# A change to a kernel

A Trainium2 kernel in raw Bass. Each change is traced through the code before it is run; then its result is given, and at the end why.

## The inputs

From the reference program:

~~~python
D_MODEL = 1024
BATCH = 1
SEQ = 256
DEPTH = 2
DEC_BATCH = 8
DEC_SEQ = 4
PAST_LEN = 2048
PAGE_SIZE = 128
N_MIXERS = 2
N_A_LAYERS = (DEPTH + 1) // 2
N_B_LAYERS = DEPTH // 2
CHUNK = 128
D_A = 2 * D_MODEL
N_GROUPS_A = 8
D_GROUP_A = D_A // N_GROUPS_A
D_B = D_MODEL
CONV_W = 3
PEER_HEADS = 8
N_KEYS = 128
N_EXPERTS = N_KEYS * N_KEYS
D_QUERY = 256
D_HALF = D_QUERY // 2
TOPK_HALF = 16
TOPK = 16
PEER_BLOCK = 256
EPS = 1e-6
kernel_name = "hybrid_gmlp_shortconv_peer_step"
_drawn_inputs = setup_inputs
def setup_inputs(seed: int = 0) -> dict:
    key = jax.random.key(seed)
    ks = jax.random.split(key, 20)
    f32 = jnp.float32
    nrm = lambda k, shape, scale: jax.random.normal(k, shape, f32) * scale
    return {
        "x_prompt": nrm(ks[0], (BATCH, SEQ, D_MODEL), 1.0),
        "x_sample": nrm(ks[1], (DEC_BATCH, DEC_SEQ, D_MODEL), 1.0),
        "state_conv": nrm(ks[2], (N_B_LAYERS, DEC_BATCH, CONV_W - 1, D_B), 0.5),
        "norm_mix": 1.0 + nrm(ks[3], (DEPTH, D_MODEL), 0.02),
        "norm_ffn": 1.0 + nrm(ks[4], (DEPTH, D_MODEL), 0.02),
        "norm_final": 1.0 + nrm(ks[5], (D_MODEL,), 0.02),
        "a_w_in": nrm(ks[6], (N_A_LAYERS, D_MODEL, 2 * D_A), D_MODEL ** -0.5),
        "a_ln_g": 1.0 + nrm(ks[7], (N_A_LAYERS, D_A), 0.02),
        "a_ln_b": nrm(ks[8], (N_A_LAYERS, D_A), 0.02),
        "a_w_s": nrm(ks[9], (N_A_LAYERS, N_GROUPS_A, CHUNK, CHUNK), CHUNK ** -0.5),
        "a_b_s": 1.0 + nrm(ks[10], (N_A_LAYERS, N_GROUPS_A, CHUNK), 0.02),
        "a_w_out": nrm(ks[11], (N_A_LAYERS, D_A, D_MODEL), D_A ** -0.5),
        "b_w_in": nrm(ks[12], (N_B_LAYERS, D_MODEL, 3 * D_B), D_MODEL ** -0.5),
        "b_conv_w": nrm(ks[13], (N_B_LAYERS, CONV_W, D_B), CONV_W ** -0.5),
        "b_w_out": nrm(ks[14], (N_B_LAYERS, D_B, D_MODEL), D_B ** -0.5),
        "peer_w_query": nrm(ks[15], (DEPTH, D_MODEL, PEER_HEADS * D_QUERY), D_MODEL ** -0.5),
        "peer_sub_keys": nrm(ks[16], (DEPTH, PEER_HEADS, 2, N_KEYS, D_HALF), D_HALF ** -0.5),
        "peer_expert_u": nrm(ks[17], (DEPTH, N_EXPERTS, D_MODEL), D_MODEL ** -0.5),
        "peer_expert_v": nrm(ks[18], (DEPTH, N_EXPERTS, D_MODEL), 0.5 * PEER_HEADS ** -0.5),
    }
def setup_inputs(seed=0):
    import zlib
    import numpy as np
    out = dict(_drawn_inputs(seed))
    spreads = {}
    factors = {'norm_ffn': 3.031, 'norm_final': 7.282, 'a_ln_g': 2.82, 'a_ln_b': 4.316}
    for name, (base, spread) in spreads.items():
        noise = np.random.default_rng([zlib.crc32(name.encode()), seed]).standard_normal(out[name].shape)
        drawn = base * np.exp(spread * noise) if base else spread * noise
        out[name] = __import__('jax').numpy.asarray(drawn.astype(out[name].dtype))
    for name, factor in factors.items():
        out[name] = (out[name] * factor).astype(out[name].dtype)
    return out
~~~

## The kernel

This version passes the check below. Parts that the changes do not touch are left out, as marked.

~~~python
from contextlib import ExitStack
import numpy as np
import concourse.bass as bass
from concourse import mybir
F32 = mybir.dt.float32
U32 = mybir.dt.uint32
ALU = mybir.AluOpType
ACT = mybir.ActivationFunctionType
AX_X = mybir.AxisListType.X
P = 128
D = 1024
KD = D // P
DA = 2 * D
KA = DA // P
LAYERS = 2
NT = 3
ROWS = [128, 128, 32]
COL = [0, 128, 256]
LCOL = [0, 0, 128]
TOK = 288
PASSES = [(0, (0,)), (0, (1, 2)), (1, (0,)), (1, (1, 2))]
WIDTH = [128, 160, 128, 160]
MAXW = max(WIDTH)
SB, SS = 8, 4
HEADS, NKEYS, TOPK = 8, 128, 16
HP = 2 * HEADS
EXPERTS = NKEYS * NKEYS
GROUPS = 8
EPS = 1e-6
FOLD = P // 32
FHEADS = HEADS // FOLD
NEG = -3.0e38
WCOLS = 256
WRING = 3
LAYER_CHUNKS = [
# ... lines 36 to 42 left out
CHUNKS = LAYER_CHUNKS[0] + LAYER_CHUNKS[1]
LAYER_CHUNK0 = [0, len(LAYER_CHUNKS[0])]
PASS_CHUNK0 = [sum(len(LAYER_CHUNKS[l]) for l, _ in PASSES[:n]) for n in range(len(PASSES) + 1)]
KEPT = [(1, 5, 9, 12, 14, 29, 30, 31), (0, 2, 4, 6, 8, 10, 13, 15, 18)]
LATE_B = 8
LATE_AT = {15: 8, 23: 12}
LATE_CHUNKS = {16 + b // 2: b // 2 - LATE_B // 2 for b in range(LATE_B, HP, 2)}
KEEP = len(KEPT[0])
GAIN_ROW, LN_ROW = {("mix", 0): 0, ("ffn", 0): 1, ("mix", 1): 2, ("ffn", 1): 3, ("final", 1): 4}, 5
RING = 7
DIAGS = 4
TILE_ITEMS = [HEADS * TOPK, HEADS * TOPK, FHEADS * TOPK]
ITEMS = [(l, t, i) for l in range(LAYERS) for t in range(NT) for i in range(TILE_ITEMS[t])]
ITEM0 = {(l, t): ITEMS.index((l, t, 0)) for l in range(LAYERS) for t in range(NT)}
LAST = {lt: n + TILE_ITEMS[lt[1]] - 1 for lt, n in ITEM0.items()}
# ... lines 58 to 61 left out
    def take(what, of):
        counts[what] += 1
        return of[(counts[what] - 1) % len(of)]
# ... lines 65 to 85 left out
HOME, USES = plan_homes()
def scores_of(l, t):
    if t == 2:
        return [(0, HP)]
    return ([(0, 2), (2, 2)] if (l, t) == (0, 0) else [(0, 4)]) + [(b, 4) for b in range(4, HP, 4)]
def scores_for(l, t, i):
    return [("s", l, t, b, n) for b, n in scores_of(l, t) if b <= 2 * i < b + n][0]
def calls_of(l, t):
    heads = HEADS if t < 2 else FHEADS
    return ([(0, 1), (1, 1)] if (l, t) == (0, 0) else [(0, 2)]) + [(i, 2) for i in range(2, heads, 2)]
def plan_scores():
    out, used, count = {}, [None, None], -1
    for l in range(LAYERS):
        for t in range(NT):
            for b, _ in scores_of(l, t):
                at = 2 * ((l, t, b) == (0, 0, 2))
                count += not at
                out[l, t, b] = count % 2, at, None if at else used[count % 2]
                used[count % 2] = (l, t, b // 2)
    return out
SCORES = plan_scores()
def scanned_before(l, t, first):
    return SCORES[l, t, first][2]
def mixer_steps(n):
    l, tiles = PASSES[n]
    mm = 4 / 2400.0
    blk, row = 1.14 * KD * WIDTH[n] * mm, KD * WCOLS * mm
    out = []
    def norm(which, behind):
        for t in tiles:
            out.append(("DVE", ("nstat", which, l, t), 0.3 if which == "ffn" else 1.5, [behind(t)]))
            out.append(("ACT", ("root", which, l, t), 1.6, [("nstat", which, l, t)]))
        for j in range(2):
            out.append(("PE", ("gb", which, l, tiles[0], j), 0.6, []))
            out.append(("DVE", ("napply", which, l, tiles[0], j), 0.7 * len(tiles),
                        [("gb", which, l, tiles[0], j), ("root", which, l, tiles[-1])]))
    def transposed(which):
        for t in tiles:
            for j in range(2):
                out.append(("PE", ("xT", l, which, t, j), 0.7, [("napply", which, l, tiles[0], j)]))
                out.append(("ACT", ("xT read", l, which, t, j), 0.6, [("xT", l, which, t, j)]))
    def quarter(which, q, behind):
        out.append(("PE", ("xT", 0, which, 0, q), 0.4, [behind]))
        out.append(("ACT", ("xT read", 0, which, 0, q), 0.5, [("xT", 0, which, 0, q)]))
# ... lines 130 to 138 left out
        x_read = ("xT read", l, "mix", tiles[-1], 1)
    if l == 0:
        for c in range(8):
            out.append(("PE", ("v", c, tiles[0]), row, [x_read]))
# ... lines 143 to 181 left out
        def late(first):
            for b in range(first, first + 4):
                out.append(("PE", ("q", 2, b), 1.14 * KD * P * mm, [("xT read", 1, "ffn", 0, 1)]))
                out.append(("ACT", ("q read", 2, b), 0.35, [("q", 2, b)]))
            out.append(("PE", ("s", 1, 0, first, 4), 0.7, [("q read", 2, first + 3)]))
            out.append(("ACT", ("s read", 1, 0, first, 4), 0.6,
                        [("s", 1, 0, first, 4), ("route", *scanned_before(1, 0, first), SCANNED)]))
# ... lines 189 to 206 left out
            out.append(("PE", ("out", l, c, h, tiles[0]), row, [gated]))
            if 2 in tiles:
                out.append(("PE", ("oq", l, c, h), 0.6, [gated]))
        out.append(("DVE", ("add", l, c, tiles[0]), 0.85, [("out", l, c, 1 - l, tiles[0])]))
# ... lines 211 to 228 left out
        out.append(("PE", ("q", n, b), blk, [("xT read", l, "ffn", tiles[-1], 1 if n else 3)]))
# ... lines 230 to 232 left out
                out.append(("PE", ("s", l, tiles[0], b0, count), 0.7, [("q read", n, b)]))
                scanned = scanned_before(l, tiles[0], b0)
                out.append(("ACT", ("s read", l, tiles[0], b0, count), 0.6,
                            [("s", l, tiles[0], b0, count)] + ([("route", *scanned, SCANNED)] if scanned else [])))
    if 2 in tiles:
        out.append(("PE", ("s", l, 2, 0, HP), 2.0, [("q read", n, HP - 1)]))
        out.append(("ACT", ("s read", l, 2, 0, HP), 0.6,
                    [("s", l, 2, 0, HP), ("route", *scanned_before(l, 2, 0), SCANNED)]))
    return out
PARTS = [0.45, 0.65, 0.65, 0.45, 0.65, 0.5, 0.4, 0.5, 0.5, 0.4, 0.5, 0.6, 0.7, 0.7, 1.0]
SCANNED, SCORED, PICKED = 4, 11, len(PARTS) - 1
def route_steps(l, t, i):
    n = dict(calls_of(l, t))[i]
    out = [("DVE", ("route", l, t, i, part), cost * n, [] if part else [("s read", *scores_for(l, t, i)[1:])])
           for part, cost in enumerate(PARTS)]
    return out + [("ACT", ("exp", l, t, i), 1.8, [("route", l, t, i, SCORED)]),
                  ("DVE", ("recip", l, t, i), 0.5, [("exp", l, t, i)])]
def final_steps(t):
    if t == 2:
        return [("ACT", ("x2q", 1, 2), 1.4, [("add", 1, 3, 2)]),
                ("PE", ("gq", 1, 2), 0.9, []),
                ("DVE", ("qstat", 1, 2), 1.0, [("vdone", 1, 2), ("x2q", 1, 2)]),
                ("PE", ("qsum", 1, 2), 0.2, [("qstat", 1, 2)]),
                ("ACT", ("qroot", 1, 2), 0.2, [("qsum", 1, 2)]),
                ("DVE", ("qapply", 1, 2), 0.7, [("gq", 1, 2), ("qroot", 1, 2)])]
    return [("DVE", ("nstat", "final", 1, t), 1.5, [("vdone", 1, t)]),
            ("ACT", ("root", "final", 1, t), 1.6, [("nstat", "final", 1, t)])] + [
        step for j in range(2) for step in (
            ("PE", ("gb", "final", 1, t, j), 0.9, []),
            ("DVE", ("napply", "final", 1, t, j), 0.7, [("gb", "final", 1, t, j), ("root", "final", 1, t)]))]
ENGINES = ("DVE", "ACT", "PE")
BANKS = 6
READ = {"xT": "xT read", "v": "v read", "u": "u read", "bch": "bch read", "q": "q read", "s": "s read",
        "mix": "gate", "out": "add", "vq": "vq read", "vf": "vf read", "oq": "oq read", "of": "add",
        "gb": "napply", "lnb": "lnrow", "gq": "qapply", "qsum": "qroot", "rr": "rscale"}
def group_of(k):
    if k[0] == "out":
        return (k[0], k[1], k[2], k[4])
    return ("vq", k[1] // 2) if k[0] == "vq" else k[:3] if k[0] == "oq" else k
def reader(group):
    if group[0] == "bch":
        _, n, b = group
        c, m = divmod(b // 2, 3)
        return (("bch read", n, b), ("conv z", n, c), ("conv gate", n, c))[m]
    return (READ[group[0]], *group[1:], *([2] if group[0] == "of" else []))
ROOM = {
# ... lines 279 to 285 left out
def due(k):
    return ITEM0[k[1], k[2]] + k[3] * TOPK - RING - 2
def plan_steps():
    early = [s for s in mixer_steps(1) if s[1][1:3] == ("mix", 0) or s[1][0].startswith("xT") and s[1][2] == "mix"]
    stats = [s for s in early if s[1][0] in ("nstat", "root")]
    first = mixer_steps(0)
# ... lines 292 to 294 left out
    at = [k for _, k, _, _ in ahead].index(("q read", 0, 6)) + 1
    ahead[at:at] = route_steps(0, 0, 0)
    at = [k for _, k, _, _ in ahead].index(("s read", 0, 0, 0, 2)) + 1
    ahead[at:at] = [s for s in stats if s[0] == "ACT"]
    at = [k for _, k, _, _ in ahead].index(("first norm",)) + 1
# ... lines 300 to 317 left out
    def ready(e, k, behind, p):
        slow = 2 if k[0] in ("v read", "vq read", "u read", "bch read", "q read", "gate", "conv z", "conv gate") else 1
        lag = {who: 0 if who == e else slow if who == "PE" else 1 for who in ENGINES}
        if any(b not in turn or turn[b] > p - (turn[b] >= 0) * lag[by.get(b, "DVE")] for b in behind):
            return False
        if e == "PE" and group_of(k) not in opened:
            was = opened[-BANKS]
            return turn.get(reader(was), 2 * len(ITEMS)) <= p
        return True
# ... lines 327 to 361 left out
    for k, at in turn.items():
# ... lines 363 to 365 left out
PLAN, TURN, TURNS = plan_steps()
TURNS = max(TURNS, len(ITEMS) + 2)
def planned(engine, kinds):
    return [k for p in range(-1, TURNS) for k in PLAN[engine].get(p, []) if k[0] in kinds]
ROOTS = [(k[1], k[2], k[3]) if k[0] == "nstat" else ("ln", 0, k[1]) for k in planned("DVE", ("nstat", "lnstat"))]
ROUTES = [k[1:4] for k in planned("DVE", ("route",)) if k[4] == PICKED]
EXPS = [h for k in planned("ACT", ("exp",)) for h in ((k[1], k[2], k[3] + j) for j in range(dict(calls_of(*k[1:3]))[k[3]]))]
FORM = {r: g for g, r in READ.items() if r not in ("gate", "add", "napply", "lnrow", "qapply", "rscale")}
PE_STEPS = tuple(READ)
def plan_groups():
    groups, last, place = {}, {}, 0
# ... lines 377 to 395 left out
    done = 0
# ... lines 397 to 402 left out
G = plan_groups()
QUARTERS = [(k[0][:2], *k[1:]) for k in planned("ACT", ("vq read", "oq read"))]
def plan_chunks():
    after, parts = [], 0
# ... lines 407 to 423 left out
CHUNK_AFTER = plan_chunks()
def trunk(nc, x_tok, w_chunks, rows, ln_gain, ln_bias, w_s, b_s, conv_w, conv_state, sub_keys,
          expert_uv, gains_c, ident_c, iota_c, fold_c, tril_c, smask_c, ws2_c,
          y_tok, v_rows, conv_prompt, conv_sample):
    with ExitStack() as ctx:
        def sb(name, shape, dt=F32):
            return ctx.enter_context(nc.sbuf_tensor(name, shape, dt))
        def sem(name):
            return ctx.enter_context(nc.semaphore(name))
        x = [sb(f"x{t}", [P, D]) for t in range(NT)]
        xn = [sb(f"xn{t}", [P, D]) for t in range(NT)]
        xT = sb("xT", [P, KD, MAXW])
        wring = sb("wring", [P, WRING, KD, WCOLS])
        kept = sb("kept", [P, KEEP, KD, WCOLS])
        uvring = sb("uvring", [P, RING, 2 * D])
        arena = sb("arena", [P, KA * MAXW + DA])
        keys = sb("keys", [P, HP, NKEYS])
# ... lines 441 to 445 left out
        ident = sb("ident", [P, P])
# ... lines 447 to 457 left out
        rstd = sb("rstd", [P, NT])
        msq = sb("msq", [P, NT])
        warm = sb("warm", [1, 1])
        msq4 = sb("msq4", [P, NT, 4])
        idx = [sb(f"idx{t}", [P, TILE_ITEMS[t]], U32) for t in range(NT)]
        gate = [sb(f"gate{t}", [P, TILE_ITEMS[t]]) for t in range(NT)]
        esum = [sb(f"esum{t}", [P, HEADS]) for t in range(NT)]
        erec = esum
        a_raw = sb("a_raw", [P, TOPK])
        a_gelu = sb("a_gelu", [P, TOPK])
        wgt = sb("wgt", [P, TOPK])
        diag = sb("diag", [P, DIAGS, 64])
        twin = sb("twin", [P, 64])
        turned = sb("turned", [P, 512])
        quarters = turned[:, :]
        x2q = keys[:, 0:2, :].rearrange("p a b -> p (a b)")
        yq, squares = turned[:, 0:256], turned[:, 256:512]
# ... lines 475 to 483 left out
        cposf = sb("cposf", [P, 4 * TOPK])
# ... lines 485 to 503 left out
        psum = ctx.enter_context(nc.psum_tensor("psum", [P, 8 * 512], F32))
        acc = psum[:, BANKS * 512:8 * 512]
        def bank(key, n=512, rows=P, at=0):
            b = G[key][1]
            return psum[0:rows, b * 512 + at:b * 512 + at + n]
# ... lines 509 to 513 left out
        rows_landed, keys_landed = sem("rows_landed"), sem("keys_landed")
# ... lines 515 to 521 left out
        group_done = sem("group_done")
        vector_read, scalar_read = sem("vector_read"), sem("scalar_read")
        step = sem("step")
        xn2_spread = sem("xn2_spread")
        root_asked, root_taken = sem("root_asked"), sem("root_taken")
        ln_done, ws_ready = sem("ln_done"), sem("ws_ready")
        hastened = sem("hastened")
        scanned, scored, routed, exp_done = sem("scanned"), sem("scored"), sem("routed"), sem("exp_done")
        uv_landed = [sem(f"uv_landed{r}") for r in range(RING)]
        dotted, gelu_done, weighed = sem("dotted"), sem("gelu_done"), sem("weighed")
        twin_ready, normalised = sem("twin_ready"), sem("normalised")
        diag_ready = sem("diag_ready")
        v_tensor, acc_read = sem("v_tensor"), sem("acc_read")
        acc_turned = sem("acc_turned")
        x2_quartered, quarter_stat = sem("x2_quartered"), sem("quarter_stat")
        conv_ready = sem("conv_ready")
        v_rows_out, conv_out, y_out = sem("v_rows_out"), sem("conv_out"), sem("y_out")
        N_CONST = 9
        block = ctx.enter_context(nc.Block())
        def wait_group(e, key):
            e.wait_ge(group_done, G[key][0])
        def wait_norm(e, which, l, t, j=1):
            if (which, l, t) == ("ffn", 0, 0):
                e.wait_ge(first_normed, 1)
                return
            e.wait_ge(vector_read, G["gb", which, l, t if which == "final" else min(t, 1), j][3])
        def place_of(n):
            kind, at = HOME[n]
            if kind == "kept":
                return kept[:, at, :, :], kept_landed[at]
            if kind == "late":
                return late, late_landed
            if kind == "arena":
                return v[0].rearrange("p (k c) -> p k c", k=KD), arena_landed
            if kind == "slot":
                return uvring[:, at, :].rearrange("p (k c) -> p k c", k=KD), slot_landed[at]
            return wring[:, at, :, :], w_landed[at]
        def wait_unused(e, n):
            kind, what = CHUNK_AFTER[n]
            if kind == "part":
                e.wait_ge(part_used, what)
            else:
                wait_group(e, what)
        @block.sync
        def _(sp):
            def load_chunk(n):
                l = 0 if n < PASS_CHUNK0[2] else 1
                c = n - max(p for p in PASS_CHUNK0 if p <= n)
                if c in KEPT[l] and n not in (c, PASS_CHUNK0[2] + c):
                    return
                if l == 1 and c in LATE_CHUNKS and n < PASS_CHUNK0[3]:
                    return
                if HOME[n] == ("arena", 0):
                    wait_group(sp, ("mix", 0, GROUPS - 1))
                if HOME[n] == ("late", 0):
                    wait_group(sp, ("mix", 1, GROUPS - 1))
                if HOME[n] == ("kept", 0) and l == 1:
                    wait_group(sp, ("mix", 1, GROUPS - 1))
                    sp.wait_ge(v_rows_out, 16)
                if HOME[n] in (("slot", 0), ("slot", 1)):
                    sp.wait_ge(ln_done, 2)
                if USES[HOME[n]][0] != n:
                    wait_unused(sp, USES[HOME[n]][USES[HOME[n]].index(n) - 1])
                place, landed = place_of(n)
                sp.dma_start(place, w_chunks[LAYER_CHUNK0[l] + c]).then_inc(landed, 16)
            sp.dma_start(x[0][:, 0:512], x_tok[0:P, 0:512]).then_inc(half_landed, 16)
            sp.dma_start(x[0][:, 512:D], x_tok[0:P, 512:D]).then_inc(x_landed[0], 16)
            place, landed = place_of(0)
            for q, done in ((1, quarter_landed[1]), (2, quarter_landed[2]), (3, landed)):
                s = slice(2 * q, 2 * q + 2)
                sp.dma_start(place[:, s, :], w_chunks[0][:, s, :]).then_inc(done, 16)
            place, landed = place_of(1)
            for s, done in ((slice(0, KD // 2), second_landed), (slice(KD // 2, KD), landed)):
                sp.dma_start(place[:, s, :], w_chunks[1][:, s, :]).then_inc(done, 16)
            for n in range(2, PASS_CHUNK0[2]):
                load_chunk(n)
                if 18 <= n < 20:
                    half = slice((n - 18) * HEADS, (n - 17) * HEADS)
                    sp.dma_start(keys[:, half, :], sub_keys[0][:, half, :]).then_inc(keys_landed, 16)
            wait_group(sp, ("s", 0, 2, 0, HP))
            sp.dma_start(keys[:, :, :], sub_keys[1]).then_inc(keys_landed, 16)
            for n in range(PASS_CHUNK0[2], PASS_CHUNK0[3]):
                load_chunk(n)
            late_chunks = {6: (20, 21), 10: (22, 23)}
            for c in range(PASS_CHUNK0[4] - PASS_CHUNK0[3]):
                for early in late_chunks.get(c, ()):
                    load_chunk(PASS_CHUNK0[3] + early)
                if c not in LATE_CHUNKS:
                    load_chunk(PASS_CHUNK0[3] + c)
            for t in range(2):
                wait_norm(sp, "final", 1, t)
                sp.dma_start(y_tok[COL[t]:COL[t] + ROWS[t], :], xn[t][0:ROWS[t], :]).then_inc(y_out, 16)
            sp.wait_ge(vector_read, G["gq", 1, 2][3])
            for q in (0, 1):
                sp.dma_start(y_tok[COL[2]:TOK, 256 * q:256 * (q + 1)], yq[32 * q:32 * q + 32, :]).then_inc(y_out, 16)
            sp.wait_ge(y_out, 16 * (2 + 4))
        @block.gpsimd
        def _(pool):
            wait_group(pool, ("v", 1, 0))
            for row in range(2):
                pool.dma_start(ln_full[:, row, :], (ln_gain, ln_bias)[row].partition_broadcast(P)
                               ).then_inc(ln_landed, 16)
            wait_group(pool, ("v", 4, 0))
            for dst, src in (
                (tril[:, :], tril_c), (wsm[:, :, :], w_s), (smask[:, :, :], smask_c), (ws2[:, :, :], ws2_c),
                (bias[:, :], b_s), (iota[:, :], iota_c), (fold[:, :], fold_c),
                (convw[:, :, :], conv_w), (state[:, :, :, :], conv_state),
            ):
                pool.dma_start(dst, src).then_inc(const_landed, 16)
            pool.dma_start(all_biases, b_s[0:GROUPS, :].rearrange("a b -> (a b)").partition_broadcast(P)
                           ).then_inc(bias_landed, 16)
            wait_group(pool, ("v", 7, 0))
            pool.dma_start(ffn_gain, rows[GAIN_ROW["ffn", 0]].partition_broadcast(P)).then_inc(ffn_gain_landed, 16)
            for t in (1, 2):
                pool.dma_start(x[t][0:ROWS[t], :], x_tok[COL[t]:COL[t] + ROWS[t], :]).then_inc(x_landed[t], 16)
            pool.dma_start(table, rows).then_inc(rows_landed, 16)
            for n, (l, t, i) in enumerate(ITEMS):
                if n < TOPK:
                    if n < 2:
                        pool.wait_ge(hastened, n + 1)
                    elif n == 8:
                        pool.wait_ge(routed, 1)
                elif i % TOPK == 0 and (l, t, i // TOPK) in ROUTES:
                    pool.wait_ge(routed, ROUTES.index((l, t, i // TOPK)) + 1)
                if ("slot", n) in USES:
                    wait_unused(pool, USES["slot", n][-1])
                if n >= RING:
                    pool.wait_ge(v_tensor, n - RING + 1)
                pool.indirect_dma_start(
                    uvring[:, n % RING, :], None, expert_uv,
                    bass.IndirectOffsetOnAxis(ap=idx[t][:, i:i + 1], axis=0),
                ).then_inc(uv_landed[n % RING], 16)
        @block.tensor
        def _(pe):
            def open_group(key):
                before = G[key][4]
                if before is not None:
                    pe.wait_ge(scalar_read if G[before][2] == "scalar" else vector_read, G[before][3])
            def scalar_has_read(key):
                pe.wait_ge(scalar_read, G[key][3])
            def chunk(n, c):
                m = PASS_CHUNK0[n] + c
                place, landed = place_of(m)
                if HOME[m][0] == "late":
                    loads = 1
                elif HOME[m][0] == "kept":
                    loads = 3 if n >= 2 and c in LATE_CHUNKS else n // 2 + 1
                else:
                    loads = USES[HOME[m]].index(m) + 1
                pe.wait_ge(landed, 16 * loads)
                return place
            def row_of(r, cols):
                pe.wait_ge(ident_landed, 16)
                pe.wait_ge(rows_landed, 16)
                return ident[64:P, 64 + r:65 + r].to_broadcast([64, P]), table[:, cols]
            def weigh(n):
                l, t, _ = ITEMS[n]
                first, last, row = n == ITEM0[l, t], n == LAST[l, t], uvring[:, n % RING, :]
                if first and n:
                    pe.wait_ge(acc_read, list(LAST).index((l, t)))
                pe.wait_ge(diag_ready, n + 1)
                if t == 2:
                    for q in range(4):
                        mm = nc.tensor.matmul(acc[32 * q:32 * q + 32, 0:256], diag[:, n % DIAGS, 0:32],
                                              row[:, D + 256 * q:D + 256 * (q + 1)], start=first, stop=last)
                else:
                    for c in range(2):
                        for i in range(2):
                            j = i if c == 0 else 1 - i
                            mm = nc.tensor.matmul(acc[64 * j:64 * j + 64, 512 * i:512 * (i + 1)],
                                                  diag[64 * i:64 * i + 64, n % DIAGS, :],
# ... lines 693 to 695 left out
            def blocks(n, name, b, act, cols):
                w = chunk(n, {"u": 8, "bch": 0, "q": 24 if n < 2 else 16}[name] + b // 2)
                key, j = (name, n, b), b % 2
                open_group(key)
                for k in range(KD):
                    mm = nc.tensor.matmul(bank(key, WIDTH[n]), w[:, k, j * P:(j + 1) * P], act[:, k, 0:cols],
                                          start=(k == 0), stop=(k == KD - 1))
                mm.then_inc(group_done, 1)
            def quarter_sums(key, at, act, w, start, stop):
                b0 = G[key][1] * 512 + at
                for kk in (0, 2, 4, 6, 1, 3, 5, 7):
                    f = 32 * (kk // 2)
                    mm = nc.tensor.matmul(psum[f:f + 32, b0:b0 + WCOLS], act[:, kk, :], w[:, kk, :],
                                          start=start and kk % 2 == 0, stop=stop and kk % 2 == 1)
                return mm
            def do(k):
                kind = k[0]
                if kind == "xT":
                    _, l, which, t, j = k
                    pe.wait_ge(ident_landed, 16)
                    if (l, t) == (0, 0):
                        if which == "ffn":
                            pe.wait_ge(vector_read, G["out", 0, j, 0][3])
                        elif j % 2 == 0:
                            pe.wait_ge((half_landed, x_landed[0])[j // 2], 16)
                        open_group(k)
                        for m in range(2):
                            c = (2 * j + m) * P
                            mm = nc.tensor.transpose(bank(k, P, at=m * P), x[0][:, c:c + P], ident[:, :])
                        mm.then_inc(group_done, 1)
                        return
                    wait_norm(pe, which, l, t, j)
                    open_group(k)
                    r = ROWS[t]
                    for m in range(4):
                        c = (4 * j + m) * P
                        mm = nc.tensor.transpose(bank(k, r, at=m * P), xn[t][0:r, c:c + P], ident[0:r, 0:r])
                    mm.then_inc(group_done, 1)
                elif kind == "v":
                    _, c, t = k
# ... lines 736 to 815 left out
                elif kind == "mix":
# ... lines 817 to 827 left out
                    for t in tiles:
# ... lines 829 to 835 left out
                        for j in range(2):
                            b = 2 * g + j
                            mm = nc.tensor.matmul(both[:, j, cols], v[t][0:r, b * P:(b + 1) * P], m,
                                                  start=(n == 0), stop=(n == 0 or j == 1))
                    mm.then_inc(group_done, 1)
                elif kind == "out":
                    _, l, c, h, t = k
# ... lines 843 to 846 left out
                    if c == 0:
                        if l == 0:
                            pe.wait_ge(vector_read, G["mix", n, 4 * h + 3][3])
                        else:
                            pe.wait_ge(vector_read, G["bch", n, 3 * KD - 1][3])
                    if h == 0:
                        open_group(key)
# ... lines 854 to 857 left out
                    if h == last:
                        mm.then_inc(group_done, 1)
                    elif n == 0:
                        mm.then_inc(part_used, 1)
                elif kind == "q":
                    _, n, b = k
                    if b == 0:
                        scalar_has_read(("xT", n // 2, "ffn", PASSES[n][1][-1], 1 if n else 3))
                    blocks(n, "q", b, lateT if n == 2 else xT, WIDTH[n])
                elif kind == "s":
                    _, l, t, first, count = k
                    n = 2 * l + (t > 0)
                    pe.wait_ge(keys_landed, 16 * (l + 2))
                    scalar_has_read(("q", n, first + count - 1))
                    open_group(k)
# ... lines 873 to 878 left out
                    else:
                        b0 = G[k][1] * 512
                        for f in range(FOLD):
                            for m in range(2 * FHEADS):
                                hp = 2 * FHEADS * f + m
                                mm = nc.tensor.matmul(
                                    psum[32 * f:32 * f + 32, b0 + m * NKEYS:b0 + (m + 1) * NKEYS],
                                    qT[:, hp, P:MAXW], keys[:, hp, :], start=True, stop=True)
                    mm.then_inc(group_done, 1)
            def keep_busy(tile, count, at):
                for _ in range(count):
                    nc.tensor.matmul(at, tile[:, :], tile[:, :], start=True, stop=True)
            pe.wait_ge(step, 1)
            keep_busy(zeros, 6, acc[:, 0:P])
            for p in range(-1, TURNS):
# ... lines 894 to 907 left out
            def read(key, out, func, n, rows=P, scale=1.0):
                wait_group(act, key)
                nc.scalar.activation(out, bank(key, n, rows), func, scale=scale).then_inc(scalar_read, 1)
# ... lines 911 to 1024 left out
            def turn_sum(l, t):
                if t == 2:
                    turns.append((l, t))
                    return
                act.wait_ge(v_tensor, LAST[l, t] + 1)
                if turns:
                    act.wait_ge(acc_read, len(turns))
                if summed:
                    wait_group(act, summed[-1])
                turns.append((l, t))
                nc.scalar.copy(turned[0:64, :], acc[64:P, 0:512])
                nc.scalar.copy(turned[64:P, :], acc[0:64, 512:D]).then_inc(acc_turned, 1)
# ... lines 1037 to 1058 left out
        def _(dve):
            steps = [0]
            def did(instruction):
                steps[0] += 1
                instruction.then_inc(step, 1)
                return steps[0]
            def after(n):
                dve.wait_ge(step, n)
            def take_root(t):
                r = ROWS[t]
                after(steps[0])
                nc.vector.tensor_scalar(root[0:r, t:t + 1], msq[0:r, t:t + 1], EPS, None, ALU.add
                                        ).then_inc(root_asked, 1)
            def have_root(which, l, t):
                r = ROWS[t]
                dve.wait_ge(root_taken, ROOTS.index((which, l, t)) + 1)
                after(did(nc.vector.reciprocal(rstd[0:r, t:t + 1], root[0:r, t:t + 1])))
            def weight_prep():
                dve.wait_ge(const_landed, 16 * N_CONST)
                after(steps[0])
                for g in range(GROUPS):
                    nc.vector.copy_predicated(wsm[:, g, :], tril[:, :], zeros[:, :])
                    nc.vector.copy_predicated(wsm2[:, g, :, :], smask[:, :, :],
                                              ws2[:, g:g + 1, :].to_broadcast([32, SB, SS]))
                dve.drain().then_inc(ws_ready, 1)
            def route(l, t, i, part):
                V = nc.vector
                H = dict(calls_of(l, t))[i]
# ... lines 1087 to 1091 left out
                def first(lists):
                    for values, best, _ in lists:
                        V.max(best[:, 0:8], values)
                    dve.drain()
                def replace(lists):
                    for values, best, _ in lists:
                        V.match_replace(values, best[:, 0:8], values, NEG)
                    dve.drain()
                def second(lists):
                    for values, best, _ in lists:
                        V.max(best[:, 8:16], values)
                    dve.drain()
                def places(lists, at):
                    for values, best, where in lists:
                        V.max_index(where[:, at:at + 8], best[:, at:at + 8], values)
                    return dve.drain()
# ... lines 1108 to 1198 left out
            def do(k):
# ... lines 1200 to 1340 left out
                elif kind == "conv gate":
# ... lines 1342 to 1344 left out
                    for j in range(2):
# ... lines 1346 to 1348 left out
                        if j == 0:
                            did(done)
                    done.then_inc(vector_read, 1)
                    if n == 3 and c == 3:
                        dve.drain().then_inc(conv_ready, 1)
# ... lines 1354 to 1358 left out
                                            ).then_inc(vector_read, 1)
                    dve.wait_ge(vector_read, G[key][3])
                    did(nc.vector.scalar_tensor_tensor(
                        out=xn[t][0:r, s], in0=x[t][0:r, s], scalar=1.0 / D, in1=x[t][0:r, s],
                        op0=ALU.mult, op1=ALU.mult, accum_out=msq4[0:r, t, c:c + 1]))
                elif kind == "qstat":
                    dve.wait_ge(x2_quartered, 1)
                    dve.wait_ge(v_tensor, LAST[1, 2] + 1)
                    after(did(nc.vector.tensor_tensor(x2q, x2q, acc[:, 0:256], ALU.add)))
                    nc.vector.scalar_tensor_tensor(
                        out=squares, in0=x2q, scalar=1.0 / D, in1=x2q, op0=ALU.mult, op1=ALU.mult,
                        accum_out=msq[:, 2:3]).then_inc(quarter_stat, 1)
                elif kind == "qapply":
                    dve.wait_ge(scalar_read, G["qsum", 1, 2][3])
                    after(did(nc.vector.reciprocal(rstd[:, 2:3], root[:, 2:3])))
                    wait_group(dve, ("gq", 1, 2))
                    nc.vector.scalar_tensor_tensor(
                        out=yq, in0=x2q, scalar=rstd[:, 2:3], in1=bank(("gq", 1, 2), 256),
                        op0=ALU.mult, op1=ALU.mult).then_inc(vector_read, 1)
                elif kind == "route":
                    route(*k[1:])
                elif kind == "recip":
                    _, l, t, i = k
                    H = dict(calls_of(l, t))[i]
                    dve.wait_ge(exp_done, EXPS.index((l, t, i + H - 1)) + 1)
                    after(did(nc.vector.reciprocal(erec[t][:, i:i + H], esum[t][:, i:i + H])))
                    g = gate[t][:, i * TOPK:(i + H) * TOPK].rearrange("p (a b) -> p a b", b=TOPK)
                    nc.vector.tensor_tensor(g, g, erec[t][:, i:i + H].unsqueeze(2).to_broadcast([P, H, TOPK]),
                                            ALU.mult).then_inc(normalised, 1)
            def dot(n):
                _, t, i = ITEMS[n]
                slot, c = n % RING, n % TOPK
                dve.wait_ge(uv_landed[slot], 16 * (n // RING + 1))
                nc.vector.scalar_tensor_tensor(
                    out=uvring[:, slot, 0:D], in0=uvring[:, slot, 0:D], scalar=1.0, in1=xn[t][:, :],
                    op0=ALU.mult, op1=ALU.mult, accum_out=a_raw[:, c:c + 1]).then_inc(dotted, 1)
            def add_sum(l, t):
                dve.wait_ge(v_tensor, LAST[l, t] + 1)
                if t == 2:
                    for q in range(4):
                        s = slice(256 * q, 256 * (q + 1))
                        done = nc.vector.tensor_tensor(x[2][0:32, s], x[2][0:32, s], acc[32 * q:32 * q + 32, 0:256],
                                                       ALU.add)
                        if q < 3:
                            did(done)
                else:
                    for i in range(2):
                        rows = slice(64 * i, 64 * i + 64)
                        did(nc.vector.tensor_tensor(x[t][rows, 0:512], x[t][rows, 0:512],
                                                    acc[rows, 512 * i:512 * (i + 1)], ALU.add))
                    dve.wait_ge(acc_turned, 2 * l + t + 1)
                    done = nc.vector.tensor_tensor(x[t][:, 512:D], x[t][:, 512:D], turned[:, :], ALU.add)
                done.then_inc(acc_read, 1)
                after(steps[0])
                dve.wait_ge(acc_read, list(LAST).index((l, t)) + 1)
            did(nc.vector.memset(zeros[:, :], 0.0))
            did(nc.vector.memset(eps[:, :], EPS))
# ... lines 1416 to 1421 left out
            dve.wait_ge(const_landed, 16 * N_CONST)
            nc.vector.tensor_tensor(twin[:, :], ident[:, 0:64], ident[:, 64:P], ALU.add).then_inc(twin_ready, 1)
            for p in range(TURNS):
                if p in ITEM0.values():
                    l, t, _ = ITEMS[p]
                    wait_norm(dve, "ffn", l, t)
                    if t == 2:
                        dve.wait_ge(xn2_spread, (FOLD - 1) * (l + 1))
                if p < len(ITEMS):
                    dot(p)
                for lt, end in LAST.items():
                    if p == end + 2 and lt != (1, 2):
                        add_sum(*lt)
                for k in PLAN["DVE"].get(p, []):
                    do(k)
_OUTS = {"y_tok": (TOK, D), "v_rows": (32, DA), "conv_prompt": (P, KD, 2), "conv_sample": (P, KD, SB, 2)}
def kernel(x_prompt, x_sample, state_conv, norm_mix, norm_ffn, norm_final,
           a_w_in, a_ln_g, a_ln_b, a_w_s, a_b_s, a_w_out,
           b_w_in, b_conv_w, b_w_out,
           peer_w_query, peer_sub_keys, peer_expert_u, peer_expert_v):
    import concourse.bacc as bacc
    from concourse.bass_utils import run_bass_kernel_spmd
    matrices = {"a_in": a_w_in[0], "a_out": a_w_out[0], "wq0": peer_w_query[0], "wq1": peer_w_query[1],
                "b_in": b_w_in[0], "b_out": b_w_out[0]}
    rows = np.arange(P)
    a = {
        "x_tok": np.concatenate([np.asarray(x_prompt).reshape(-1, D), np.asarray(x_sample).reshape(-1, D)]),
        "w_chunks": np.stack([np.asarray(matrices[m])[r:r + D, c:c + WCOLS].reshape(KD, P, WCOLS).transpose(1, 0, 2)
                              for m, c, r in CHUNKS]),
        "rows": np.concatenate([np.asarray(g).reshape(-1, D) for g in
                                (norm_mix[0], norm_ffn[0], norm_mix[1], norm_ffn[1], norm_final,
                                 a_ln_g, a_ln_b, np.zeros((64 - LN_ROW - 4, D), np.float32))]),
        "ln_gain": np.asarray(a_ln_g),
        "ln_bias": np.asarray(a_ln_b),
        "w_s": np.asarray(a_w_s)[0].transpose(2, 0, 1),
        "ws2_c": np.tile(np.asarray(a_w_s)[0].transpose(2, 0, 1)[0:SS, :, 0:SS], (SB, 1, 1)),
        "b_s": np.concatenate([np.asarray(a_b_s).reshape(GROUPS, P), np.zeros((P - GROUPS, P), np.float32)]),
        "conv_w": np.asarray(b_conv_w)[0].reshape(3, KD, P).transpose(2, 0, 1),
        "conv_state": np.asarray(state_conv)[0].reshape(SB, 2, KD, P).transpose(3, 2, 0, 1),
        "sub_keys": np.asarray(peer_sub_keys).reshape(LAYERS, HP, NKEYS, P).transpose(0, 3, 1, 2),
        "expert_uv": np.concatenate([np.asarray(peer_expert_u), np.asarray(peer_expert_v)], axis=-1
                                    ).reshape(LAYERS * EXPERTS, 2 * D),
        "gains_c": np.stack([np.asarray(g).reshape(KD, P).T for g in (norm_mix[0], norm_ffn[0])], axis=1),
        "ident_c": np.eye(P, dtype=np.float32),
        "iota_c": np.tile(np.arange(TOPK, dtype=np.float32), (P, 1)),
        "fold_c": (rows[:, None] % 32 == np.arange(32)[None, :]).astype(np.float32),
        "tril_c": (rows[:, None] > rows[None, :]).astype(np.uint32),
        "smask_c": ((np.arange(32)[:, None, None] // SS == np.arange(SB)[None, :, None])
                    & (np.arange(32)[:, None, None] % SS <= np.arange(SS)[None, None, :])).astype(np.uint32),
    }
    nc = bacc.Bacc("TRN2", target_bir_lowering=False, num_devices=1, dynamic_dma_scratch_size=2048)
    arrays, aps = {}, {}
    for name, arr in a.items():
        arrays[name + "_dram"] = arr = np.ascontiguousarray(arr)
        aps[name] = nc.dram_tensor(name + "_dram", arr.shape, mybir.dt.from_np(arr.dtype), kind="ExternalInput").ap()
    for name, shape in _OUTS.items():
        aps[name] = nc.dram_tensor(name + "_dram", shape, F32, kind="ExternalOutput").ap()
    trunk(nc, **aps)
    got = run_bass_kernel_spmd(nc, [arrays], core_ids=[0]).results[0]
    y = got["y_tok_dram"]
    return (y[:256].reshape(1, 256, D), y[256:].reshape(SB, SS, D),
            got["v_rows_dram"].reshape(1, SB, SS, DA),
            got["conv_prompt_dram"].transpose(2, 1, 0).reshape(1, 1, 2, D),
            got["conv_sample_dram"].transpose(2, 3, 1, 0).reshape(1, SB, 2, D))
~~~

## The check

Each version is built for the chip and then run in the instruction-level simulator with its race detector on. The run must end, and the outputs must be finite and agree with the reference within bounds. A version can fail by a data race, a semaphore race, a deadlock, NaN or inf, wrong values, a read of memory that it has not written, or a refusal by the build. The simulator fills memory that was never written with NaN and refuses most reads of bytes that still belong to an earlier tile.

## Change 1, to the kernel above

~~~diff
--- before.py
+++ after.py
@@ -238,6 +238,8 @@
         out.append(("PE", ("s", l, 2, 0, HP), 2.0, [("q read", n, HP - 1)]))
         out.append(("ACT", ("s read", l, 2, 0, HP), 0.6,
                     [("s", l, 2, 0, HP), ("route", *scanned_before(l, 2, 0), SCANNED)]))
+    if n == 3:
+        out.append(("ACT", ("x2q", 1, 2), 1.4, [("add", 1, 3, 2), ("s read", 1, 2, 0, HP)]))
     return out
 PARTS = [0.45, 0.65, 0.65, 0.45, 0.65, 0.5, 0.4, 0.5, 0.5, 0.4, 0.5, 0.6, 0.7, 0.7, 1.0]
 SCANNED, SCORED, PICKED = 4, 11, len(PARTS) - 1
@@ -249,9 +251,8 @@
                   ("DVE", ("recip", l, t, i), 0.5, [("exp", l, t, i)])]
 def final_steps(t):
     if t == 2:
-        return [("ACT", ("x2q", 1, 2), 1.4, [("add", 1, 3, 2)]),
-                ("PE", ("gq", 1, 2), 0.9, []),
-                ("DVE", ("qstat", 1, 2), 1.0, [("vdone", 1, 2), ("x2q", 1, 2)]),
+        return [("PE", ("gq", 1, 2), 0.9, []),
+                ("DVE", ("qstat", 1, 2), 0.6, [("vdone", 1, 2)]),
                 ("PE", ("qsum", 1, 2), 0.2, [("qstat", 1, 2)]),
                 ("ACT", ("qroot", 1, 2), 0.2, [("qsum", 1, 2)]),
                 ("DVE", ("qapply", 1, 2), 0.7, [("gq", 1, 2), ("qroot", 1, 2)])]
@@ -461,6 +462,7 @@
         msq4 = sb("msq4", [P, NT, 4])
         idx = [sb(f"idx{t}", [P, TILE_ITEMS[t]], U32) for t in range(NT)]
         gate = [sb(f"gate{t}", [P, TILE_ITEMS[t]]) for t in range(NT)]
+        halves = sb("halves", [P, 2], U32)
         esum = [sb(f"esum{t}", [P, HEADS]) for t in range(NT)]
         erec = esum
         a_raw = sb("a_raw", [P, TOPK])
@@ -528,6 +530,7 @@
         hastened = sem("hastened")
         scanned, scored, routed, exp_done = sem("scanned"), sem("scored"), sem("routed"), sem("exp_done")
         uv_landed = [sem(f"uv_landed{r}") for r in range(RING)]
+        halves_ready, v_landed = sem("halves_ready"), sem("v_landed")
         dotted, gelu_done, weighed = sem("dotted"), sem("gelu_done"), sem("weighed")
         twin_ready, normalised = sem("twin_ready"), sem("normalised")
         diag_ready = sem("diag_ready")
@@ -593,11 +596,14 @@
             place, landed = place_of(1)
             for s, done in ((slice(0, KD // 2), second_landed), (slice(KD // 2, KD), landed)):
                 sp.dma_start(place[:, s, :], w_chunks[1][:, s, :]).then_inc(done, 16)
-            for n in range(2, PASS_CHUNK0[2]):
+            for n in range(2, 26):
                 load_chunk(n)
-                if 18 <= n < 20:
-                    half = slice((n - 18) * HEADS, (n - 17) * HEADS)
-                    sp.dma_start(keys[:, half, :], sub_keys[0][:, half, :]).then_inc(keys_landed, 16)
+            for half in (slice(0, HEADS), slice(HEADS, HP)):
+                sp.dma_start(keys[:, half, :], sub_keys[0][:, half, :]).then_inc(keys_landed, 16)
+            for n in (29, 32, 30, 31, 26, 34, 35, 36, 27, 28):
+                load_chunk(n)
+            for n in range(37, PASS_CHUNK0[2]):
+                load_chunk(n)
             wait_group(sp, ("s", 0, 2, 0, HP))
             sp.dma_start(keys[:, :, :], sub_keys[1]).then_inc(keys_landed, 16)
             for n in range(PASS_CHUNK0[2], PASS_CHUNK0[3]):
@@ -617,11 +623,11 @@
             sp.wait_ge(y_out, 16 * (2 + 4))
         @block.gpsimd
         def _(pool):
-            wait_group(pool, ("v", 1, 0))
+            wait_group(pool, ("v", 4, 0))
             for row in range(2):
                 pool.dma_start(ln_full[:, row, :], (ln_gain, ln_bias)[row].partition_broadcast(P)
                                ).then_inc(ln_landed, 16)
-            wait_group(pool, ("v", 4, 0))
+            wait_group(pool, ("v", 6, 0))
             for dst, src in (
                 (tril[:, :], tril_c), (wsm[:, :, :], w_s), (smask[:, :, :], smask_c), (ws2[:, :, :], ws2_c),
                 (bias[:, :], b_s), (iota[:, :], iota_c), (fold[:, :], fold_c),
@@ -630,7 +636,7 @@
                 pool.dma_start(dst, src).then_inc(const_landed, 16)
             pool.dma_start(all_biases, b_s[0:GROUPS, :].rearrange("a b -> (a b)").partition_broadcast(P)
                            ).then_inc(bias_landed, 16)
-            wait_group(pool, ("v", 7, 0))
+            wait_group(pool, ("mix", 0, GROUPS - 1))
             pool.dma_start(ffn_gain, rows[GAIN_ROW["ffn", 0]].partition_broadcast(P)).then_inc(ffn_gain_landed, 16)
             for t in (1, 2):
                 pool.dma_start(x[t][0:ROWS[t], :], x_tok[COL[t]:COL[t] + ROWS[t], :]).then_inc(x_landed[t], 16)
@@ -647,6 +653,15 @@
                     wait_unused(pool, USES["slot", n][-1])
                 if n >= RING:
                     pool.wait_ge(v_tensor, n - RING + 1)
+                if n == LAST[1, 2]:
+                    pool.wait_ge(halves_ready, 1)
+                    for h, done in ((0, uv_landed[n % RING]), (1, v_landed)):
+                        pool.indirect_dma_start(
+                            uvring[:, n % RING, h * D:(h + 1) * D], None,
+                            expert_uv.rearrange("e (h d) -> (e h) d", h=2),
+                            bass.IndirectOffsetOnAxis(ap=halves[:, h:h + 1], axis=0),
+                        ).then_inc(done, 16)
+                    continue
                 pool.indirect_dma_start(
                     uvring[:, n % RING, :], None, expert_uv,
                     bass.IndirectOffsetOnAxis(ap=idx[t][:, i:i + 1], axis=0),
@@ -679,11 +694,17 @@
                 first, last, row = n == ITEM0[l, t], n == LAST[l, t], uvring[:, n % RING, :]
                 if first and n:
                     pe.wait_ge(acc_read, list(LAST).index((l, t)))
+                if (l, t) == (1, 2) and first:
+                    pe.wait_ge(x2_quartered, 1)
+                    nc.tensor.matmul(acc[:, 0:256], ident[:, :], x2q, start=True, stop=False)
                 pe.wait_ge(diag_ready, n + 1)
+                if n == LAST[1, 2]:
+                    pe.wait_ge(v_landed, 16)
                 if t == 2:
                     for q in range(4):
                         mm = nc.tensor.matmul(acc[32 * q:32 * q + 32, 0:256], diag[:, n % DIAGS, 0:32],
-                                              row[:, D + 256 * q:D + 256 * (q + 1)], start=first, stop=last)
+                                              row[:, D + 256 * q:D + 256 * (q + 1)],
+                                              start=first and l == 0, stop=last)
                 else:
                     for c in range(2):
                         for i in range(2):
@@ -701,6 +722,14 @@
                     mm = nc.tensor.matmul(bank(key, WIDTH[n]), w[:, k, j * P:(j + 1) * P], act[:, k, 0:cols],
                                           start=(k == 0), stop=(k == KD - 1))
                 mm.then_inc(group_done, 1)
+            def first_queries(b, ks):
+                w = chunk(0, 24)
+                for k in ks:
+                    if k % 2 == 0:
+                        scalar_has_read(("xT", 0, "ffn", 0, k // 2))
+                    mm = nc.tensor.matmul(bank(("q", 0, b), P), w[:, k, b * P:(b + 1) * P], xT[:, k, 0:P],
+                                          start=(k == 0), stop=(k == KD - 1))
+                return mm
             def quarter_sums(key, at, act, w, start, stop):
                 b0 = G[key][1] * 512 + at
                 for kk in (0, 2, 4, 6, 1, 3, 5, 7):
@@ -714,6 +743,10 @@
                     _, l, which, t, j = k
                     pe.wait_ge(ident_landed, 16)
                     if (l, t) == (0, 0):
+                        if which == "ffn" and j == 3:
+                            for b in range(2):
+                                open_group(("q", 0, b))
+                                first_queries(b, range(0, 2))
                         if which == "ffn":
                             pe.wait_ge(vector_read, G["out", 0, j, 0][3])
                         elif j % 2 == 0:
@@ -861,8 +894,11 @@
                         mm.then_inc(part_used, 1)
                 elif kind == "q":
                     _, n, b = k
+                    if n == 0 and b < 2:
+                        first_queries(b, range(2, KD)).then_inc(group_done, 1)
+                        return
                     if b == 0:
-                        scalar_has_read(("xT", n // 2, "ffn", PASSES[n][1][-1], 1 if n else 3))
+                        scalar_has_read(("xT", n // 2, "ffn", PASSES[n][1][-1], 1))
                     blocks(n, "q", b, lateT if n == 2 else xT, WIDTH[n])
                 elif kind == "s":
                     _, l, t, first, count = k
@@ -1362,18 +1398,16 @@
                         out=xn[t][0:r, s], in0=x[t][0:r, s], scalar=1.0 / D, in1=x[t][0:r, s],
                         op0=ALU.mult, op1=ALU.mult, accum_out=msq4[0:r, t, c:c + 1]))
                 elif kind == "qstat":
-                    dve.wait_ge(x2_quartered, 1)
                     dve.wait_ge(v_tensor, LAST[1, 2] + 1)
-                    after(did(nc.vector.tensor_tensor(x2q, x2q, acc[:, 0:256], ALU.add)))
                     nc.vector.scalar_tensor_tensor(
-                        out=squares, in0=x2q, scalar=1.0 / D, in1=x2q, op0=ALU.mult, op1=ALU.mult,
+                        out=squares, in0=acc[:, 0:256], scalar=1.0 / D, in1=acc[:, 0:256], op0=ALU.mult, op1=ALU.mult,
                         accum_out=msq[:, 2:3]).then_inc(quarter_stat, 1)
                 elif kind == "qapply":
                     dve.wait_ge(scalar_read, G["qsum", 1, 2][3])
                     after(did(nc.vector.reciprocal(rstd[:, 2:3], root[:, 2:3])))
                     wait_group(dve, ("gq", 1, 2))
                     nc.vector.scalar_tensor_tensor(
-                        out=yq, in0=x2q, scalar=rstd[:, 2:3], in1=bank(("gq", 1, 2), 256),
+                        out=yq, in0=acc[:, 0:256], scalar=rstd[:, 2:3], in1=bank(("gq", 1, 2), 256),
                         op0=ALU.mult, op1=ALU.mult).then_inc(vector_read, 1)
                 elif kind == "route":
                     route(*k[1:])
@@ -1434,6 +1468,15 @@
                         add_sum(*lt)
                 for k in PLAN["DVE"].get(p, []):
                     do(k)
+                if p == TURN["route", 1, 2, 0, PICKED]:
+                    last_idx = idx[2][:, TILE_ITEMS[2] - 1:TILE_ITEMS[2]]
+                    after(did(nc.vector.tensor_copy(cposf[:, 0:1], last_idx)))
+                    for h in range(2):
+                        done = nc.vector.tensor_scalar(halves[:, h:h + 1], cposf[:, 0:1], 2.0, float(h),
+                                                       ALU.mult, ALU.add)
+                        if h == 0:
+                            did(done)
+                    done.then_inc(halves_ready, 1)
 _OUTS = {"y_tok": (TOK, D), "v_rows": (32, DA), "conv_prompt": (P, KD, 2), "conv_sample": (P, KD, SB, 2)}
 def kernel(x_prompt, x_sample, state_conv, norm_mix, norm_ffn, norm_final,
            a_w_in, a_ln_g, a_ln_b, a_w_s, a_b_s, a_w_out,
~~~

### Trace

1. The hunks in order.
 - Plan: `x2q` moves from `final_steps(2)` into `mixer_steps(3)`, behind `add 1 3 2` and `s read 1 2`.
 - New SBUF `halves` [128,2] U32, 8 bytes per partition; new semaphores `halves_ready` and `v_landed`.
 - SP: chunks 2..25, both key halves, then 29,32,30,31,26,34,35,36,27,28, then 37 onward.
 - Pool: `ln_full` behind v 4, constants behind v 6, `ffn_gain`, `x[1..2]` and `table` behind mix 7. Item `LAST[1, 2]` splits into two half-row gathers.
 - PE `weigh`: an identity matmul seeds `acc[:, 0:256]` with `x2q`; `start=first and l == 0`; the last item waits for `v_landed`.
 - PE: `first_queries` opens q 0 and q 1 before the `xT` quarter 3 of tile 0.
 - DVE: `qstat` and `qapply` read `acc` instead of `x2q`; the computation of `halves` is added.

2. SP coverage. PASS_CHUNK0[1] is 32: q starts at 24 and has 8 chunks. The new lists cover 26 to 36 except 33. Chunk 33 is c = 1 of pass 1, which is in `KEPT[0]`, and `n not in (c, PASS_CHUNK0[2] + c)` makes `load_chunk(33)` return. The omission closes on that line.

3. Could SP block by loading 32 ahead of 26..28? `wait_unused` waits for the previous entry in `USES[HOME[n]]`. If chunk 32 followed 28 in one ring slot, SP would wait for a use of a chunk not yet loaded. `plan_homes` is partly left out, so the homes cannot be named. Chunks 29, 30 and 31 are kept chunks, and their place ahead of ring chunks is harmless unless they have earlier users. The question stays open, with no fault shown.

4. Keys: two DMAs still give 32 on `keys_landed` before any layer 1 load; `keys_landed, 16 * (l + 2)` asks 32 and then 48. Closed. SP enqueues them after chunk 25, so they are not behind a q score.

5. Pool delays. Mix 7 of pass 0 must not need `ffn_gain`, `table` or `x[1..2]`. `row_of` waits for `rows_landed`, and a `gb` or `lnb` before mix 0 would cycle with the new wait. Pass 0's ffn norm goes by `first_normed`, and the LN gain and bias are in `ln_full`, loaded without that wait. `lnb` placement is in left-out lines. `mix` needs constants, behind v 6, which precedes it. No cycle can be shown.

6. `first_queries`. At `xT` quarter 3, q 0 and q 1 run k = 0,1 with `start=(k == 0)`, each waiting for ACT's read of quarter 0. Then quarter 3 is transposed into its own group. At the q step k runs 2..7, waiting for quarters 1, 2, 3, and `stop` comes at 7; `group_done` is still incremented in the old order: quarter 3, q 0, q 1. Both blocks use chunk 24, and b = 0,1 selects columns 0..255. Does the early open meet a bank still held? `open_group` waits for the recorded previous reader, so memory is safe. A cycle would need that reader to depend on quarter 3, while the predecessor is six groups back. The exact groups are in `plan_groups`, partly left out. The first q's wait for index 3 moves into `first_queries` at k = 6. The old wait's replacement with a constant 1 serves n ≥ 1 only. Closed.

7. The seed. ITEM0[1,2] = 288 + 256 = 544, LAST[1,2] = 575. At item 544 PE waits `acc_read` ≥ 5, so the (1,1) sum has been read. Then `x2_quartered` ≥ 1, then identity matmul with `start=True` over 128 partitions and columns 0..255 of one bank. By the Trainium skill's PSUM page that sets the bits for all four quadrants, so the later `start=False` products add. Item 544 passes `first and l == 0` = False. For layer 0 `start=first` stands. The sum is x + expert output, what the removed add formed.

8. Does `x2q` overwrite keys in use? It is keys blocks 0 and 1, the two halves of head 0. ACT's x2q is now planned behind `s read 1 2`, which reads that score, so PE has finished it. Score steps of late heads touch 8..15. The ACT body of x2q is left out. PE's new wait needs only ACT to reach x2q, which needs DVE's `add 1 3 2`, earlier than route (1,2). No cycle is seen.

9. The split gather. Item 575 uses slot 575 % 7 = 1. Loads of slot 1 are n = 1, 8, ..., 575: 83, and `dot` waits 16 * (575 // 7 + 1) = 16 * 83. The first half gives that increment; the second gives `v_landed` 16, awaited by PE. The `v_tensor` wait at 569 frees the slot from item 568. The row view is [65536, 1024], and the index 2*idx + h is at most 65535, exact in fp32. `calls_of(1, 2)` is [(0, 2)], so `TURN["route", 1, 2, 0, PICKED]` is the only call and covers columns 0..31. Pool asks for `halves_ready` only at 575, long after.

10. Is `idx[2]` settled when `tensor_copy` reads it on DVE? No printed wait stands in front; the end of `route` is left out, and it may drain. `cposf` itself is followed by `after(did(...))` before both `tensor_scalar` reads. The first column's write precedes the second's on one in-order engine. Open only at the hidden end of `route`.

11. `qstat`. It waits `v_tensor` ≥ 576, so `acc` is complete. The instruction is now `in0=acc[:, 0:256]`, `in1=acc[:, 0:256]`, both tensor operands in PSUM. Is that legal? The Trainium skill's PSUM page allows a VectorE instruction at most one tensor input from PSUM; a second is read as zeros, and no error is raised on the chip. The exceptions are pointer scalars and the match pairs; neither fits. Before the change both inputs were `x2q` in SBUF.

12. `qapply`. `in0=acc[:, 0:256]` and `in1=bank(("gq", 1, 2), 256)` are again two PSUM tensors, in different banks. The old form had one SBUF input, `x2q`. `scalar=rstd` is a pointer and does not count. So two instructions break the rule on every schedule. With zeros as the second operand the mean square would be 0 and the sample outputs 0, so a lenient build would leave wrong values rather than a race. A model that ignores the rule would compute the intended numbers.

13. Weighing. The certain fault is the pair of two-PSUM-input instructions in `qstat` and `qapply`; it does not depend on timing. It is met at the build if operands are checked, and otherwise as wrong sample rows. Behind it rank the possible SP wait on a home for chunk 32 and the unshown order of the `idx` read. The counts of the seed, the gather and the early queries close. The forecast is a refusal by the build for an operand the hardware does not allow, with doubt over whether that rule is enforced.

Verdict before the run: the build refuses it (chance of passing: 30 in 100).

### Result

The version was refused by the build.

~~~text
AssertionError: scalar_tensor_tensor: in0 and in1 cannot both be in PSUM; an instruction reads at most one non-scalar input from PSUM (copy one to SBUF first)
  line 1522, in kernel: trunk(nc, **aps)
  line 1094, in trunk: @block.vector
  line 1470, in _: do(k)
  line 1402, in do: nc.vector.scalar_tensor_tensor(
~~~

## Trying a fix

Steps 11 and 12 found it: the message's `in0` and `in1` are `acc[:, 0:256]` twice in `qstat`. `qapply` repeats the slip with `acc` and `bank(("gq", 1, 2), 256)`. One copy of the finished sum into `x2q` serves both and keeps the PE seed.

~~~diff
--- before.py
+++ after.py
@@ -1400,6 +1400,7 @@
                 elif kind == "qstat":
                     dve.wait_ge(v_tensor, LAST[1, 2] + 1)
+                    after(did(nc.vector.tensor_copy(x2q, acc[:, 0:256])))
                     nc.vector.scalar_tensor_tensor(
-                        out=squares, in0=acc[:, 0:256], scalar=1.0 / D, in1=acc[:, 0:256], op0=ALU.mult, op1=ALU.mult,
+                        out=squares, in0=x2q, scalar=1.0 / D, in1=x2q, op0=ALU.mult, op1=ALU.mult,
                         accum_out=msq[:, 2:3]).then_inc(quarter_stat, 1)
                 elif kind == "qapply":
@@ -1408,5 +1409,5 @@
                     wait_group(dve, ("gq", 1, 2))
                     nc.vector.scalar_tensor_tensor(
-                        out=yq, in0=acc[:, 0:256], scalar=rstd[:, 2:3], in1=bank(("gq", 1, 2), 256),
+                        out=yq, in0=x2q, scalar=rstd[:, 2:3], in1=bank(("gq", 1, 2), 256),
                         op0=ALU.mult, op1=ALU.mult).then_inc(vector_read, 1)
                 elif kind == "route":
~~~

`qstat` then reads only SBUF and `qapply` one PSUM tensor. The copy overwrites `x2q` after `v_tensor` reaches 576, so the seed matmul has read it, and `after(did(...))` orders the reads behind the write. No new space is needed. The refusal may have hidden a race on the `idx[2]` read, an unsettled early group of `first_queries`, or SP waiting on chunk 32. Those leave real doubt, but passing is more likely than not. Chance of passing: 66 in 100.

The patched version failed with a data race.

~~~text
RaceCondition: Single-core race (core 0)
READ(idx2) without proper synchronization with prior op WRITE(idx2) which is DVE instruction #1683, but this READ is only synchronized with DVE instructions through #1682.
Prior Instruction I-15659 : DVE TensorScalarPtr out=[dt.uint32@idx2_set:[[32, 128], [1, 32]]] in=[dt.float32@cposf_set:[[64, 128], [32, 2], [1, 16]], 16384] op0=AluOpType.add reverse0=False op1=AluOpType.bypass reverse1=False apply_transpose=False is_tensor_scalar_addr=False is_scalar_tensor_tensor=False is_tensor_tensor_scan=False negate_second_output=False  update:S[routed]++1
Current Instruction I-15660 : DVE TensorCopy out=[dt.float32@cposf_set:[[64, 128], [1, 1]]] in=[dt.uint32@idx2_set+31:[[32, 128], [1, 1]]]  update:S[step]++1
~~~

### A second try, on top of the first

The operand refusal is gone, and a race that it hid now shows, the one step 10 left open. The prior instruction, #1683, is the DVE write of all 32 columns of `idx2`, and it increments `routed`. The current one is the `tensor_copy` of `last_idx`, at offset 31, which the change placed right after `do(k)`. DVE is synchronized only through #1682, because nothing waits for `routed` on DVE; queue order alone does not make the written data visible. The copy also overwrites `cposf[:, 0:1]`, which #1683 reads. The repair has to supply a DVE wait for that write's completion or an explicit drain. Pool already uses the count `ROUTES.index(...) + 1` for this purpose. The same count for `(1, 2, 0)`, placed before the copy, orders both the read and the overwrite.

~~~diff
--- before.py
+++ after.py
@@ -1471,4 +1471,5 @@
                     do(k)
                 if p == TURN["route", 1, 2, 0, PICKED]:
+                    dve.wait_ge(routed, ROUTES.index((1, 2, 0)) + 1)
                     last_idx = idx[2][:, TILE_ITEMS[2] - 1:TILE_ITEMS[2]]
                     after(did(nc.vector.tensor_copy(cposf[:, 0:1], last_idx)))
~~~

The write of `idx2` precedes the wait on DVE and carries the increment, so the wait is satisfiable and covers #1683. `ROUTES` holds one entry per route call, matching one increment each; the position of `(1, 2, 0)` comes from the plan itself. The remaining risks lie later in the run: the split gather, the seeded accumulation and the final steps on `x2q`. Their printed counts close, so passing is likelier than failing. Chance of passing: 77 in 100.

The patched version passed the check.

The run confirms both repairs together in the simulator; the patched version was not run on a chip. The patch cures the race and keeps the seed, but gives up the removal of a DVE pass, since a copy replaces the add, and `qstat` keeps its planned cost of 0.6. "Nothing waits for `routed` on DVE" and "matching one increment each" rest partly on left-out lines: the message shows just this read unordered and one increment.

## Why change 1 failed

A VectorE instruction may take at most one tensor input from PSUM, by the assertion and by the page that step 11 names. Before the change `x2q`, a view of the SBUF tensor `keys`, kept both instructions within it.

The second fault has its own rule: a DVE instruction that reads what the one before it wrote needs a wait for that write's completion, by the Trainium skill's VectorE page; the kernel also uses `dve.drain()` to that end, as in `first` and `replace`. Before the change the added read did not exist.

On a chip. The build refuses this version, so no program exists and nothing reaches a chip.

The trace in hindsight. The forecast was right. Step 11 decided it, and step 12 found the second instruction of the same kind. Recounted: `ITEM0[1, 2]` is 544, `LAST[1, 2]` is 575, its slot is 1, and 83 loads match the wait of 16 * 83.

Step 10 left the `idx[2]` read open, and step 13 ranked it behind the refusal; the first try's run showed it to be a second fault, which the refusal had hidden. Its hope that the end of `route` may drain did not hold for this write.

The doubts of steps 3, 5 and 6 rested on left-out lines, among them those of `plan_homes` and `plan_groups`. The patched version leaves the SP order, the Pool waits and `first_queries` as the change made them, so its pass settles those doubts for the simulator. It also keeps the seed of steps 7 and 8 and the split gather of step 9, and both held in that run.

To carry over. When a change accumulates a value in PSUM instead of adding it in SBUF, look at every VectorE instruction that now reads the PSUM sum and count its tensor inputs in PSUM, the same tensor given twice included; pointer scalars do not count. Where a change adds a read of what the instruction before it on the same engine wrote, look for a wait on that write's completion or a drain between them, and do not assume one in lines that are not shown.
